# A change to a kernel

A Trainium2 kernel in Tile. Each change is traced through the code before it is run; then its result is given, and at the end why.

## The inputs

From the reference program:

~~~python
D_MODEL = 1024
BATCH = 1
SEQ = 2048
DEPTH = 1
N_MIXERS = 3
EPS = 1e-6
CONV_WIDTH = 3
E_CONV = 2 * D_MODEL
HEAD_DIM = 64
ATT_HEADS = D_MODEL // HEAD_DIM
E_ATT = ATT_HEADS * HEAD_DIM
DILATION_PATTERNS = ((128, 1), (512, 4), (2048, 16))
N_DIL_GROUPS = len(DILATION_PATTERNS)
ATT_BLOCK = 128
REL_BUCKETS = 32
REL_MAX_DIST = 2048
NEG_INF = -1e30
E_SSM = D_MODEL
SSM_GROUP = 16
SSM_GROUPS = E_SSM // SSM_GROUP
SSM_STATE = 64
DT_MIN = 0.001
DT_MAX = 0.1
kernel_name = 'hybrid_conv_dilattn_s5_adaln_trunk'
_drawn_inputs = setup_inputs
def setup_inputs(seed: int = 0) -> dict:
    key = jax.random.key(seed)
    ks = iter(jax.random.split(key, 64))
    def nrm(shape, scale):
        return jax.random.normal(next(ks), shape, jnp.float32) * scale
    D = D_MODEL
    inp = {}
    inp['x'] = nrm((BATCH, SEQ, D), 1.0)
    inp['c'] = nrm((BATCH, D), 1.0)
    inp['rel_bias'] = nrm((REL_BUCKETS, N_DIL_GROUPS * ATT_HEADS), 0.1)
    inp['final_g'] = 1.0 + nrm((D,), 0.01)
    def ada(prefix):
        inp[prefix + 'ada_w'] = nrm((D, 3 * D), 0.5 * D ** -0.5)
        inp[prefix + 'ada_b'] = nrm((3 * D,), 0.01)
    def conv_layer(prefix):
        ada(prefix)
        inp[prefix + 'w_in'] = nrm((D, 4 * E_CONV), D ** -0.5)
        inp[prefix + 'conv_w'] = nrm((CONV_WIDTH, E_CONV), CONV_WIDTH ** -0.5)
        inp[prefix + 'conv_b'] = nrm((E_CONV,), 0.01)
        inp[prefix + 'w_out'] = nrm((E_CONV, D), E_CONV ** -0.5)
    conv_layer('l0_')
    ada('l1_')
    inp['l1_w_in'] = nrm((D, (3 * N_DIL_GROUPS + 1) * E_ATT), D ** -0.5)
    inp['l1_w_out'] = nrm((E_ATT, D), E_ATT ** -0.5)
    ada('l2_')
    inp['l2_w_in'] = nrm((D, 2 * E_SSM), D ** -0.5)
    inp['l2_log_dt'] = jax.random.uniform(next(ks), (SSM_GROUPS,), jnp.float32, math.log(DT_MIN), math.log(DT_MAX))
    inp['l2_lambda_re'] = -0.5 + nrm((SSM_GROUPS, SSM_STATE), 0.01)
    inp['l2_lambda_im'] = math.pi * jnp.arange(SSM_STATE, dtype=jnp.float32)[None, :] + nrm((SSM_GROUPS, SSM_STATE), 0.01)
    inp['l2_b_re'] = nrm((SSM_GROUPS, SSM_STATE, SSM_GROUP), (2 * SSM_GROUP) ** -0.5)
    inp['l2_b_im'] = nrm((SSM_GROUPS, SSM_STATE, SSM_GROUP), (2 * SSM_GROUP) ** -0.5)
    inp['l2_c_re'] = nrm((SSM_GROUPS, SSM_GROUP, SSM_STATE), SSM_STATE ** -0.5)
    inp['l2_c_im'] = nrm((SSM_GROUPS, SSM_GROUP, SSM_STATE), SSM_STATE ** -0.5)
    inp['l2_d_skip'] = nrm((E_SSM,), 1.0)
    inp['l2_w_glu'] = nrm((E_SSM, E_SSM), E_SSM ** -0.5)
    inp['l2_b_glu'] = nrm((E_SSM,), 0.01)
    inp['l2_w_out'] = nrm((E_SSM, D), E_SSM ** -0.5)
    conv_layer('l3_')
    return inp
def setup_inputs(seed=0):
    import zlib
    import numpy as np
    out = dict(_drawn_inputs(seed))
    spreads = {}
    factors = {'final_g': 35.599, 'l0_ada_b': 5.339, 'l0_conv_b': 26.422}
    for name, (base, spread) in spreads.items():
        noise = np.random.default_rng([zlib.crc32(name.encode()), seed]).standard_normal(out[name].shape)
        drawn = base * np.exp(spread * noise) if base else spread * noise
        out[name] = jnp.asarray(drawn.astype(out[name].dtype))
    for name, factor in factors.items():
        out[name] = (out[name] * factor).astype(out[name].dtype)
    return out
~~~

## The kernel

This version passes the check below.

~~~python
from contextlib import ExitStack
import concourse.bass as bass
import concourse.tile as tile
from concourse import mybir
from concourse.masks import make_identity
from concourse._compat import with_exitstack
F32 = mybir.dt.float32
F32R = mybir.dt.float32r
AF = mybir.ActivationFunctionType
ALU = mybir.AluOpType
P = 128
EPS = 1e-6
@with_exitstack
def trunk_kernel(ctx: ExitStack, tc: tile.TileContext, x, c, final_g, ada_w, ada_b,
                 w_in, conv_w, conv_b, w_out, out):
    nc = tc.nc
    S, D = x.shape
    E = w_out.shape[0]
    CW = conv_w.shape[0]
    KD = D // P
    KH = KD // 2
    NJ = E // P
    CH = 512
    NH = 2
    SH = S // NH
    ST = CH // P
    NG = 2 * NJ
    U, GC, GB, Z = range(4)
    const = ctx.enter_context(tc.tile_pool(name="const", bufs=1))
    opp = ctx.enter_context(tc.tile_pool(name="opp", bufs=33))
    wp = ctx.enter_context(tc.tile_pool(name="wp", bufs=6))
    rawp = ctx.enter_context(tc.tile_pool(name="rawp", bufs=4))
    sp = ctx.enter_context(tc.tile_pool(name="sp", bufs=4))
    elp = ctx.enter_context(tc.tile_pool(name="elp", bufs=12))
    small = ctx.enter_context(tc.tile_pool(name="small", bufs=8))
    psum = ctx.enter_context(tc.tile_pool(name="psum", bufs=8, space=bass.MemoryType.PSUM))
    dram = ctx.enter_context(tc.tile_pool(name="dram", bufs=1, space=bass.MemoryType.DRAM))
    def bank():
        return psum.tile([P, 512], F32, name="ps", tag="ps")
    def raw(name="raw"):
        return rawp.tile([P, D], F32, name=name, tag="raw")
    def el(name):
        return elp.tile([P, CH + CW - 1], F32, name=name, tag="el")
    def op(name, dt=F32R):
        return opp.tile([P, 2, CH], dt, name=name, tag="op")
    c_sb = const.tile([P, KD], F32, name="c_sb")
    nc.sync.dma_start(c_sb, c.rearrange("b (p r) -> (b p) r", p=P))
    sc = const.tile([P, KD], F32, name="sc")
    nc.scalar.activation(sc, c_sb, AF.Silu)
    ident = const.tile([P, P], F32, name="ident")
    make_identity(nc, ident)
    ones = const.tile([P, P], F32, name="ones")
    nc.vector.memset(ones, 1.0)
    ones_r = const.tile([P, P], F32R, name="ones_r")
    nc.vector.tensor_copy(ones_r, ones)
    nhalf = const.tile([P, 1], F32, name="nhalf")
    nc.vector.memset(nhalf, -0.5)
    tails = const.tile([P, NJ, CW - 1], F32, name="tails")
    nc.vector.memset(tails, 0.0)
    scale1 = const.tile([P, KD], F32, name="scale1")
    shift = const.tile([P, KD], F32, name="shift")
    cpar = const.tile([P, NJ, CW + 1], F32, name="cpar")
    y_d = dram.tile([NJ, P, S], F32, name="y_d")
    h_d = dram.tile([2, KD, P, CH], F32, name="h_d")
    gate_d = dram.tile([2, P, 512], F32, name="gate_d")
    op_d = [None] + [dram.tile([7, KH, P, 2, CH], F32, name=f"op_d{i}") for i in range(1, 4)]
    acc_d = dram.tile([S // P, P, D], F32, name="acc_d")
    def warm_up(ps, a, n):
        for _ in range(n):
            nc.tensor.matmul(ps[:, :a.shape[1]], lhsT=a[:, :P], rhs=a, start=True, stop=True)
    def in_order(mark):
        last = {}
        for i in nc.cur_bb.bb.instructions[mark:]:
            if i.engine in last:
                tc.add_manual_dep(i, last[i.engine].name, mybir.DependencyInfo(
                    mybir.DependencyClass.NoSync, mybir.DependencyReason.DATA), reason="in_order")
            last[i.engine] = i
    def square_sum(src, scratch):
        ss = small.tile([P, 1], F32, name="ss", tag="ss")
        nc.scalar.activation(scratch, src, AF.Square, scale=float(D) ** -0.5, accum_out=ss)
        return ss
    def rstd(ss):
        ms = small.tile([P, 1], F32, name="ms", tag="ms")
        nc.gpsimd.tensor_scalar_add(ms, ss, EPS)
        rs = small.tile([P, 1], F32, name="rs", tag="rs")
        nc.gpsimd.tensor_tensor(rs, ms, nhalf, ALU.pow)
        return rs
    def load_x(ci):
        xs = []
        for t in range(ci * ST, (ci + 1) * ST):
            a = op("xn", F32)
            nc.sync.dma_start(a.rearrange("p h n -> p (h n)"), x[t * P:(t + 1) * P, :])
            xs.append(a)
        return xs
    def rstds(xs):
        return [rstd(square_sum(a, op("sq", F32))) for a in xs]
    def scale_x(xs, rss, on_act=False):
        for a, rs in zip(xs, rss):
            if on_act:
                nc.scalar.mul(a, a, rs)
            else:
                nc.vector.tensor_scalar_mul(a, a, rs)
    def turn_x(xns, k):
        tp = bank()
        for t in range(ST):
            turn_one(tp, xns, k, t)
        return tp
    def turn_one(tp, xns, k, t):
        nc.tensor.transpose(tp[:, t * P:(t + 1) * P], xns[t][:, k // KH, k % KH * P:(k % KH + 1) * P], ident)
    def make_h(a, tp, k):
        nc.scalar.activation(a, tp, AF.Identity, bias=shift[:, k:k + 1], scale=scale1[:, k:k + 1])
    def split(src, hi, lo, eng):
        nc.scalar.copy(hi, src)
        eng.tensor_sub(lo, src, hi.bitcast(F32))
    def split_op(src, eng=nc.vector):
        t = op("b")
        split(src, t[:, 0], t[:, 1], eng)
        return t
    ada_v = ada_w.rearrange("(p r) (t n) -> p r t n", p=P, t=3)
    MC = 2 * P
    AR = 2
    def mod_start(k):
        m = sp.tile([P, 2, MC], F32, name="mod", tag="sp")
        nc.gpsimd.memset(m, 0.0)
        nc.gpsimd.dma_start(m[0:1], ada_b.rearrange("(o t n) -> o t n", o=1, t=3)[:, 0:2, k * P:k * P + MC])
        return m
    def load_ada(k):
        tiles = []
        for r in range(0, KD, AR):
            a = op("ada", F32).rearrange("p r (t n) -> p r t n", t=2)
            for t in range(2):
                nc.sync.dma_start(a[:, :, t, :], ada_v[:, r:r + AR, t, k * P:k * P + MC])
            tiles.append(a)
        return tiles
    def mod_sum(m, tiles, lo, hi):
        for i, a in list(enumerate(tiles))[lo:hi]:
            for r in range(AR):
                nc.vector.scalar_tensor_tensor(m, a[:, r], sc[:, i * AR + r:i * AR + r + 1], m, ALU.mult, ALU.add)
    def mod_turn(m, tiles, k):
        ps = bank()
        cols = slice(k % 2 * P, (k % 2 + 1) * P)
        for t in range(2):
            todo = [(a[:, r, t, cols], sc[:, (KD // AR - len(tiles) + i) * AR + r:][:, :1])
                    for i, a in enumerate(tiles) for r in range(AR)] + [(m[:, t, cols], ones[:, 0:1])]
            for n, (a, b) in enumerate(todo):
                nc.tensor.matmul(ps[:, t:t + 1], lhsT=a, rhs=b, start=n == 0, stop=n == len(todo) - 1)
                if n % 2 and (t, n) != (1, len(todo) - 1):
                    yield
        nc.scalar.copy(shift[:, k:k + 1], ps[:, 0:1])
        nc.scalar.add(scale1[:, k:k + 1], ps[:, 1:2], 1.0)
        yield
    def make_gate():
        m = op("gate_m", F32).rearrange("p h n -> p (h n)")
        nc.vector.memset(m, 0.0)
        nc.sync.dma_start(m[0:1], ada_b.rearrange("(o t n) -> o t n", o=1, t=3)[:, 2, :])
        loaded = []
        for r in range(KD + 1):
            if r < KD:
                a = op("ada_g", F32).rearrange("p h n -> p (h n)")
                nc.sync.dma_start(a, ada_v[:, r, 2, :])
                loaded.append((a, r))
                yield
            if r > 0:
                a, i = loaded.pop(0)
                nc.vector.scalar_tensor_tensor(m, a, sc[:, i:i + 1], m, ALU.mult, ALU.add)
                yield
        parts = [op("m_part").rearrange("p h n -> p (h n)") for _ in range(2)]
        split(m, *parts, nc.vector)
        yield
        yield
        for h in range(2):
            ps = bank()
            for n, a in enumerate(parts):
                nc.tensor.matmul(ps, lhsT=ones_r, rhs=a[:, h * 512:(h + 1) * 512], start=n == 0, stop=n == 1)
            g = el("gate")[:, :512]
            nc.scalar.copy(g, ps)
            nc.sync.dma_start(gate_d[h], g)
            yield
    def load_conv():
        rs = []
        for h in range(E // D):
            r = op("conv", F32).rearrange("p h n -> p (h n)")
            cols = slice(h * D, (h + 1) * D)
            nc.gpsimd.dma_start(r[0:CW, :], conv_w[:, cols])
            nc.gpsimd.dma_start(r[CW:CW + 1, :], conv_b[cols].unsqueeze(0))
            rs.append(r)
        return rs
    def turn_conv(rs):
        ps = bank()
        for j in range(NJ):
            i = j % KD
            nc.tensor.transpose(ps[:, j * (CW + 1):(j + 1) * (CW + 1)], rs[j // KD][:CW + 1, i * P:(i + 1) * P],
                                ident[:CW + 1, :CW + 1])
        nc.vector.tensor_copy(cpar.rearrange("p j w -> p (j w)"), ps[:, :NJ * (CW + 1)])
    w_view = w_in.rearrange("(k p) (q j n) -> p k q j n", p=P, q=4, j=NJ)
    OPERAND = {1: "A11", 2: "A12", 3: "S4", 4: "A22", 5: "S1", 6: "S2", 7: "S3"}
    def rows(g):
        return [(q, g // 2) for q in ((GC, GB) if g % 2 else (Z, U))]
    class Weights:
        def __init__(self, hf, g):
            self.a = []
            for i in range(2):
                r = raw()
                if hf < NH:
                    q, j = rows(g)[i]
                    src = w_view[:, :, q, j, :]
                else:
                    src = y_d[(hf - NH) * KD:(hf - NH + 1) * KD, :, (2 * g + i) * P:(2 * g + i + 1) * P]
                    src = src.rearrange("j p n -> p j n")
                nc.sync.dma_start(r.rearrange("p (k n) -> p k n", k=KD), src)
                self.a.append([r[:, h * CH:(h + 1) * CH] for h in range(2)])
            self.s = {}
        def sum(self, name):
            if name[0] == "A":
                return self.a[int(name[1]) - 1][int(name[2]) - 1]
            if name in self.s:
                return self.s[name]
            (a11, a12), (a21, a22) = self.a
            if name == "S1":
                d = sp.tile([P, CH], F32, name="s1", tag="sp")
                nc.vector.tensor_add(d, a21, a22)
            elif name == "S2":
                s1 = self.sum("S1")
                d = sp.tile([P, CH], F32, name="s2", tag="sp")
                nc.vector.tensor_sub(d, s1, a11)
            elif name == "S3":
                d = a21
                nc.vector.tensor_sub(d, a11, a21)
            else:
                d = self.sum("S2")
                nc.vector.tensor_sub(d, a12, d)
            self.s[name] = d
            return d
        def operand(self, p):
            t = wp.tile([P, 2, CH], F32R, name="w", tag="w")
            split(self.sum(OPERAND[p]), t[:, 0], t[:, 1], nc.vector)
            return t
    PASSES = ((1, 0), (0, 0), (0, 1))
    EARLY = ((0, 0), (1, 0), (0, 1))
    def product(ps, w, b, first, last):
        for k in range(KH):
            for n, (i, m) in enumerate(PASSES):
                nc.tensor.matmul(ps, lhsT=w[:, i, k * P:(k + 1) * P], rhs=b[k][:, m],
                                 start=first and k == 0 and n == 0, stop=k == KH - 1 and n == 2,
                                 skip_group_check=True)
    class Mixer:
        def __init__(self, hf, j):
            self.hf, self.j = hf, j
            self.sz, self.v, self.gc, self.gb = {}, {}, {}, {}
        def finish(self):
            j = self.j
            for ci in range(2):
                v = self.v[ci]
                left = tails[:, j, :] if ci == 0 else self.v[0][:, CH:CH + 2]
                nc.gpsimd.tensor_copy(v[:, 0:2], left)
                t = el("t")[:, :CH]
                nc.scalar.activation(t, v[:, 2:], AF.Identity, bias=cpar[:, j, 3:4], scale=cpar[:, j, 2:3])
                for w in (1, 0):
                    nc.vector.scalar_tensor_tensor(t, v[:, w:CH + w], cpar[:, j, w:w + 1], t, ALU.mult, ALU.add)
                nc.gpsimd.tensor_mul(t, t, self.sz[ci])
                nc.vector.tensor_mul(t, t, self.gb[ci])
                r0 = self.hf * SH + ci * CH
                nc.sync.dma_start(y_d[j, :, r0:r0 + CH], t)
                yield
            nc.gpsimd.tensor_copy(tails[:, j, :], self.v[1][:, CH:CH + 2])
    mixers = {}
    def mixer(hf, g):
        if (hf, g // 2) not in mixers:
            mixers[hf, g // 2] = Mixer(hf, g // 2)
        return mixers[hf, g // 2]
    class Pair:
        def __init__(self, hf, g):
            self.g, self.mx = g, mixer(hf, g)
            self.ps, self.c22 = {}, None
        def target(self, p):
            name = {1: "A", 2: "A", 6: "B", 7: "D", 4: "D", 5: "C", 3: "C"}[p]
            first = name not in self.ps
            if first:
                self.ps[name] = bank()
            return self.ps[name], first
        def run(self, p, w, bops):
            ps, first = self.target(p)
            product(ps, w, bops[p], first, True)
            self.take(p, ps)
        def keep_p1(self, a, eng=None):
            self.u = a
            (eng or nc.scalar.copy)(a, self.ps["A"])
        def take_c11(self, a=None):
            mx, ps = self.mx, self.ps["A"]
            if self.g % 2 == 0:
                mx.sz[0] = el("sz")[:, :CH] if a is None else a
                nc.scalar.activation(mx.sz[0], ps, AF.Silu)
            elif a is not None:
                mx.gc[0] = a
                nc.scalar.copy(a, ps)
            else:
                nc.vector.tensor_mul(mx.v[0][:, 2:], ps, mx.v[0][:, 2:])
        def take(self, p, ps):
            mx, b = self.mx, self.g % 2
            if p == 1:
                self.keep_p1(el("u")[:, :CH])
            elif p == 6:
                nc.vector.tensor_add(self.u, ps, self.u)
            elif p in (7, 5) and self.c22 is None:
                t = el("gb" if b else "v")
                if b:
                    self.c22 = mx.gb[1] = t[:, :CH]
                else:
                    mx.v[1] = t
                    self.c22 = t[:, 2:]
                nc.vector.tensor_add(self.c22, ps, self.u)
            elif p in (7, 5):
                nc.vector.tensor_add(self.c22, ps, self.c22)
            elif p == 2:
                self.take_c11()
            elif p == 4:
                t = el("gb" if b else "v")
                if b:
                    c21 = mx.gb[0] = t[:, :CH]
                else:
                    mx.v[0] = t
                    c21 = t[:, 2:]
                nc.vector.tensor_add(c21, ps, self.u)
            else:
                nc.vector.tensor_add(self.u, ps, self.u)
                if b == 0:
                    mx.sz[1] = self.u
                    nc.scalar.activation(self.u, self.u, AF.Silu)
                else:
                    if 0 in mx.gc:
                        nc.vector.tensor_mul(mx.v[0][:, 2:], mx.gc[0], mx.v[0][:, 2:])
                    nc.vector.tensor_mul(mx.v[1][:, 2:], self.u, mx.v[1][:, 2:])
    class OutPair(Pair):
        def __init__(self, hf, g):
            self.ps = {}
            self.ts = (2 * g, 2 * g + 1)
            self.last = hf == NH + 1
            self.xa = []
            for t in self.ts:
                a = op("xa", F32)
                src = acc_d[t] if self.last else x[t * P:(t + 1) * P, :]
                nc.sync.dma_start(a.rearrange("p h n -> p (h n)"), src)
                self.xa.append(a)
        def add(self, i, h, b):
            a = self.xa[i][:, h]
            nc.vector.tensor_add(a, b, a)
        def take(self, p, ps):
            if p == 1:
                self.u = el("u")[:, :CH]
                nc.scalar.copy(self.u, ps)
            elif p == 6:
                nc.vector.tensor_add(self.u, ps, self.u)
            elif p == 7:
                self.add(1, 1, ps)
                self.add(1, 1, self.u)
            elif p == 5:
                self.add(1, 1, ps)
            elif p == 2:
                self.add(0, 0, ps)
            elif p == 4:
                self.add(1, 0, ps)
                self.add(1, 0, self.u)
                self.finish(1)
            else:
                self.add(0, 1, self.u)
                self.add(0, 1, ps)
                self.finish(0)
        def finish(self, i):
            a, t = self.xa[i], self.ts[i]
            if not self.last:
                nc.sync.dma_start(acc_d[t], a.rearrange("p h n -> p (h n)"))
                return
            parts = []
            for h in range(2):
                ss = small.tile([P, 1], F32, name="ss", tag="ss")
                nc.scalar.activation(el("sq")[:, :CH], a[:, h], AF.Square, scale=float(D) ** -0.5, accum_out=ss)
                parts.append(ss)
            nc.gpsimd.tensor_add(parts[0], parts[0], parts[1])
            rs = rstd(parts[0])
            for h in range(2):
                nc.vector.scalar_tensor_tensor(a[:, h], a[:, h], rs, fg[0][:, h], ALU.mult, ALU.mult)
                nc.sync.dma_start(out[t * P:(t + 1) * P, h * CH:(h + 1) * CH], a[:, h])
    fg = []
    ORDER = (1, 6, 7, 5, 2, 4, 3)
    EU = 3
    early = [Pair(0, g) for g in list(range(0, 2 * EU, 2)) + list(range(1, 2 * EU, 2))]
    for pr in early:
        pr.target(1)
    def load_early(k):
        r = raw()[:, :2 * EU * P]
        for i, q in enumerate((Z, GC)):
            nc.sync.dma_start(r[:, i * EU * P:(i + 1) * EU * P].rearrange("p (j n) -> p j n", j=EU),
                              w_view[:, k, q, 0:EU, :])
        return r
    def split_early(k):
        hi, lo = [wp.tile([P, 2 * EU * P], F32R, name="we", tag="w") for _ in range(2)]
        split(we.pop(k), hi, lo, nc.vector)
        wk[k] = hi, lo
    def half_block():
        ts = [op("hr", F32) for _ in range(2)]
        return [ts[k // 2][:, k % 2] for k in range(KH)]
    keep = {}
    def kept(e, name):
        if early[e].g < 2 or name == "c11" and early[e].g % 2 == 0:
            return el("keep")[:, :CH]
        if not keep.get("n", 0) % 2:
            keep["t"] = op("keep", F32)
        keep["n"] = keep.get("n", 0) + 1
        return keep["t"][:, 1 - keep["n"] % 2]
    h0, h1, t2 = [], [], []
    bops = {1: [], 2: [], 3: [], 4: [], 5: [], 6: [], 7: []}
    ada, we, wk, mods = {}, {}, {}, {}
    ON_DVE = {0: 3, 6: 2}
    def sum_mod(k, half=None):
        n = ON_DVE.get(k, KD // AR)
        lo, hi = {None: (0, n), 0: (0, n // 2), 1: (n // 2, n)}[half]
        mod_sum(mods[k], ada[k], lo, hi)
    def turn_mod(k):
        k2 = k // 2 * 2
        yield from mod_turn(mods[k2], ada[k2][ON_DVE.get(k2, KD // AR):], k)
    def turn_h0(k, new=()):
        tp = bank()
        for t in range(ST):
            turn_one(tp, x0, k, t)
            if t == 0 and k > 0:
                split_early(k)
            if t < ST - 1:
                yield
        for j in new:
            yield
            yield from turn_mod(j)
        if k % KH == 0:
            h0.extend(half_block())
        make_h(h0[k], tp, k)
        bops[1 if k < KH else 2].append(split_op(h0[k]))
        yield
    def turn_h1(k):
        tp = bank()
        for t in range(ST):
            turn_one(tp, x1, k, t)
            if t < ST - 1:
                yield
        if k % KH == 0:
            h1.extend(half_block())
        make_h(h1[k], tp, k)
        make_t(k)
        split_t(k - 1)
        yield
    def make_t(k):
        if k < KH:
            nc.vector.tensor_sub(h0[k], h1[k], h0[k])
        else:
            t2.append(el("t2")[:, :CH])
            nc.vector.tensor_sub(t2[-1], h1[k], h0[k - KH])
    def split_t(k):
        if 0 <= k < KH:
            bops[5].append(split_op(h0[k]))
        elif k >= KH:
            bops[6].append(split_op(t2[k - KH]))
    def run_all(job):
        for _ in job:
            pass
    work = [(0, g + d, p) for g in range(0, 2 * EU, 2) for p in (6, 5, 7, 4, 3) for d in range(2)]
    work += [(0, g, p) for g in range(2 * EU, NG) for p in ORDER]
    work += [(1, g, p) for g in range(NG) for p in ORDER]
    work += [(hf, g, p) for hf in (2, 3) for g in range(S // P // 2) for p in ORDER]
    sequence = list(dict.fromkeys((hf, g) for hf, g, _ in sorted(work, key=lambda w: w[:2])))
    pairs = {(0, pr.g): pr for pr in early}
    weights, ready = {}, {}
    AHEAD = 4
    def load_weights(i):
        if i < len(sequence) and sequence[i] not in weights:
            weights[sequence[i]] = Weights(*sequence[i])
    def prepare(n):
        if n >= len(work):
            return
        hf, g, p = work[n]
        i = sequence.index((hf, g))
        for d in (0, 1):
            load_weights(i + d)
        ready[n] = weights[hf, g].operand(p)
    def now(f, *args):
        f(*args)
        return
        yield
    def pause(n):
        for _ in range(n):
            yield
    mark = len(nc.cur_bb.bb.instructions)
    warm_up(early[-1].ps["A"], ones, 36)
    x0 = load_x(0)
    for k in range(0, KD, 2):
        mods[k] = mod_start(k)
    ada[0] = load_ada(0)
    we[0] = load_early(0)
    we[1] = load_early(1)
    ada[2] = load_ada(2)
    we[2] = load_early(2)
    we[3] = load_early(3)
    scale_x(x0, rstds(x0), True)
    conv = load_conv()
    first = turn_h0(0)
    for _ in range(ST - 1):
        next(first)
        warm_up(early[-1].ps["A"], ones, 3)
    sum_mod(0)
    split_early(0)
    run_all(turn_mod(0))
    run_all(first)
    run_all(turn_mod(1))
    rs1 = []
    JOBS = {
        0: lambda: [now(sum_mod, 2, 0), turn_h0(1), now(sum_mod, 2, 1)],
        1: lambda: [turn_h0(2, (2,)), turn_mod(3), now(turn_conv, conv), now(sum_mod, 4, 0)],
        2: lambda: [turn_h0(3), now(sum_mod, 4, 1), now(lambda: rs1.extend(rstds(x1[:2])))],
        3: lambda: [turn_h0(4, (4,)), turn_mod(5), now(lambda: scale_x(x1[:2], rs1[:2]))],
        4: lambda: [turn_h0(5), now(sum_mod, 6), now(lambda: rs1.extend(rstds(x1[2:]))),
                    now(lambda: scale_x(x1[2:], rs1[2:]))],
        5: lambda: [turn_h0(6, (6,)), turn_h1(0), turn_mod(7), turn_h1(1)],
        6: lambda: [turn_h0(7), turn_h1(2), turn_h1(3), turn_h1(4)],
        7: lambda: [turn_h1(5), turn_h1(6), now(prepare, 0), turn_h1(7), now(prepare, 1)],
    }
    for k in range(KD):
        if k == 0:
            ada[4] = load_ada(4)
            x1 = load_x(1)
            we[4] = load_early(4)
        elif k == 1:
            we[5] = load_early(5)
            ada[6] = load_ada(6)
        elif k == 2:
            we[6] = load_early(6)
            we[7] = load_early(7)
        elif k == 3:
            load_weights(0)
        elif k == 5:
            load_weights(1)
        jobs = JOBS[k]()
        b = bops[1 if k < KH else 2][k % KH]
        slots = [(n, e) for n in range(len(EARLY)) for e in range(2 * EU)]
        if k in (KH - 1, KH):
            slots.sort(key=lambda s: s[1])
        for n, e in slots:
            i, m = EARLY[n]
            nc.tensor.matmul(early[e].ps["A"], lhsT=wk[k][i][:, e * P:(e + 1) * P], rhs=b[:, m],
                             start=k == 0 and n == 0, stop=k % KH == KH - 1 and n == 2, skip_group_check=True)
            if k == KH - 1 and n == 2:
                early[e].keep_p1(kept(e, "p1"))
            while jobs and next(jobs[0], StopIteration) is StopIteration:
                jobs.pop(0)
        for j in jobs:
            run_all(j)
    split_t(KD - 1)
    for e, pr in enumerate(early):
        pr.take_c11(kept(e, "c11"))
    in_order(mark)
    def make_t3():
        for k in range(KH):
            nc.vector.tensor_sub(h1[k], h1[KH + k], h1[k])
            bops[7].append(split_op(h1[k]))
    def make_t4():
        for k in range(KH):
            nc.vector.tensor_sub(h0[KH + k], h0[KH + k], t2[k])
            bops[4].append(split_op(h0[KH + k]))
    def make_b22():
        for k in range(KH):
            bops[3].append(split_op(h1[KH + k]))
    def make_second():
        for ci in range(2):
            xs = load_x(2 + ci)
            yield
            yield
            for a in xs:
                scale_x([a], rstds([a]))
                yield
            yield
            for k in range(KD):
                a = el("h2")[:, :CH]
                make_h(a, turn_x(xs, k), k)
                nc.sync.dma_start(h_d[ci, k], a)
                yield
        for k in range(KH):
            (b11, b21), (b12, b22) = ab = [op("hr", F32).rearrange("p h n -> h p n") for _ in range(2)]
            for ci in range(2):
                for i in range(2):
                    nc.sync.dma_start(ab[ci][i], h_d[ci, k + i * KH])
            yield
            yield
            yield from put_operands(1, k, b11, b21, b12, b22)
    def put_operands(hf, k, b11, b21, b12, b22):
        def put(p, src):
            t = split_op(src)
            nc.sync.dma_start(op_d[hf][p - 1, k], t.bitcast(F32))
        put(1, b11)
        yield
        put(2, b21)
        yield
        put(3, b22)
        yield
        t2 = el("t2")[:, :CH]
        nc.vector.tensor_sub(b11, b12, b11)
        put(5, b11)
        yield
        nc.vector.tensor_sub(t2, b22, b11)
        put(6, t2)
        yield
        nc.vector.tensor_sub(b12, b22, b12)
        put(7, b12)
        yield
        nc.vector.tensor_sub(b21, b21, t2)
        put(4, b21)
        yield
    def make_wo():
        gate = op("gate", F32)
        nc.sync.dma_start(gate, gate_d.rearrange("h p n -> p h n"))
        for hf in (2, 3):
            for k in range(KH):
                ab = [op("wr", F32) for _ in range(2)]
                for i, a in enumerate(ab):
                    j = (hf - NH) * KD + i * KH + k
                    nc.sync.dma_start(a.rearrange("p h n -> p (h n)"), w_out[j * P:(j + 1) * P, :])
                yield
                yield
                for a in ab:
                    nc.vector.tensor_mul(a, a, gate)
                    yield
                (b11, b12), (b21, b22) = [(a[:, 0], a[:, 1]) for a in ab]
                yield from put_operands(hf, k, b11, b21, b12, b22)
    def side():
        yield from make_second()
        yield from make_gate()
    jobs = []
    for n in range(2, AHEAD):
        prepare(n)
    make_t3()
    ops = [bops, {}, {}, {}]
    last = {hf: g for hf, g in sequence}
    for n, (hf, g, p) in enumerate(work):
        prepare(n + AHEAD)
        if n == 1:
            make_t4()
        if n == 3:
            make_b22()
        if (hf, g) not in pairs:
            pairs[hf, g] = Pair(hf, g) if hf < NH else OutPair(hf, g)
        pr = pairs[hf, g]
        if (hf, g, p) == (3, 0, 1):
            fg.append(op("fg", F32))
            nc.sync.dma_start(fg[0].rearrange("p h n -> p (h n)"), final_g.partition_broadcast(P))
        pr.run(p, ready.pop(n), ops[hf])
        if (hf, g, p) == (0, 2 * EU, 1):
            jobs.append(side())
        elif (hf, g, p) == (1, 0, 1):
            jobs.append(make_wo())
        if hf < 3 and g == last[hf]:
            ops[hf + 1][p] = []
            for k in range(KH):
                t = op("b")
                nc.sync.dma_start(t.bitcast(F32), op_d[hf + 1][p - 1, k])
                ops[hf + 1][p].append(t)
        if p == ORDER[-1]:
            del pairs[hf, g]
            weights.pop((hf, g), None)
            if hf < NH and g % 2:
                jobs.insert(0, pr.mx.finish())
                del mixers[hf, g // 2]
        if n % 2 == 0 or len(jobs) > 1:
            while jobs:
                if next(jobs[0], StopIteration) is StopIteration:
                    jobs.pop(0)
                    continue
                break
    for j in jobs:
        for _ in j:
            pass
_INS = ['x', 'c', 'final_g', 'l0_ada_w', 'l0_ada_b', 'l0_w_in', 'l0_conv_w', 'l0_conv_b', 'l0_w_out']
def build(shapes):
    import concourse.bacc as _bacc
    nc = _bacc.Bacc("TRN2", target_bir_lowering=False, num_devices=1)
    args = [nc.dram_tensor(f"in_{n}_dram", shapes[n], F32, kind="ExternalInput").ap() for n in _INS]
    args[0] = args[0].rearrange("b s d -> (b s) d")
    o = nc.dram_tensor("out_0_dram", shapes['x'], F32, kind="ExternalOutput").ap()
    with tile.TileContext(nc) as tc:
        trunk_kernel(tc, *args, o.rearrange("b s d -> (b s) d"))
    return nc
def kernel(**inputs):
    import numpy as _np
    from concourse.bass_utils import run_bass_kernel_spmd as _run
    arrays = {n: _np.ascontiguousarray(inputs[n]) for n in _INS}
    nc = build({n: a.shape for n, a in arrays.items()})
    r = _run(nc, [{f"in_{n}_dram": a for n, a in arrays.items()}], core_ids=[0])
    return r.results[0]["out_0_dram"]
~~~

## The check

Each version is built for the chip and then run in the instruction-level simulator with its race detector on. The run must end, and the outputs must be finite and agree with the reference within bounds. A version can fail by a data race, a semaphore race, a deadlock, NaN or inf, wrong values, a read of memory that it has not written, or a refusal by the build. The simulator fills memory that was never written with NaN and refuses most reads of bytes that still belong to an earlier tile. Tile gives a tile its slot at its first write; tiles of one tag take their slots in the order in which the code first writes them, while other ready work may be reordered; a deadlock over slots is found when the kernel is built.

## Change 1, to the kernel above

~~~diff
--- before.py
+++ after.py
@@ -64,6 +64,7 @@
     h_d = dram.tile([2, KD, P, CH], F32, name="h_d")
     gate_d = dram.tile([2, P, 512], F32, name="gate_d")
     op_d = [None] + [dram.tile([7, KH, P, 2, CH], F32, name=f"op_d{i}") for i in range(1, 4)]
+    far_d = dram.tile([2, 2, P, CH], F32, name="far_d")
     acc_d = dram.tile([S // P, P, D], F32, name="acc_d")
     def warm_up(ps, a, n):
         for _ in range(n):
@@ -271,7 +272,7 @@
     class Pair:
         def __init__(self, hf, g):
             self.g, self.mx = g, mixer(hf, g)
-            self.ps, self.c22 = {}, None
+            self.ps, self.c22, self.far = {}, None, None
         def target(self, p):
             name = {1: "A", 2: "A", 6: "B", 7: "D", 4: "D", 5: "C", 3: "C"}[p]
             first = name not in self.ps
@@ -295,10 +296,17 @@
                 nc.scalar.copy(a, ps)
             else:
                 nc.vector.tensor_mul(mx.v[0][:, 2:], ps, mx.v[0][:, 2:])
+        def recall(self):
+            self.u, c11 = [el(name)[:, :CH] for name in ("u", "c11")]
+            nc.sync.dma_start(self.u, self.far[0])
+            nc.sync.dma_start(c11, self.far[1])
+            (self.mx.gc if self.g % 2 else self.mx.sz)[0] = c11
         def take(self, p, ps):
             mx, b = self.mx, self.g % 2
             if p == 1:
                 self.keep_p1(el("u")[:, :CH])
+                if self.far is not None:
+                    nc.sync.dma_start(self.far[0], self.u)
             elif p == 6:
                 nc.vector.tensor_add(self.u, ps, self.u)
             elif p in (7, 5) and self.c22 is None:
@@ -312,7 +320,12 @@
             elif p in (7, 5):
                 nc.vector.tensor_add(self.c22, ps, self.c22)
             elif p == 2:
-                self.take_c11()
+                if self.far is None:
+                    self.take_c11()
+                else:
+                    t = el("c11")[:, :CH]
+                    self.take_c11(t)
+                    nc.sync.dma_start(self.far[1], t)
             elif p == 4:
                 t = el("gb" if b else "v")
                 if b:
@@ -460,12 +473,17 @@
     def run_all(job):
         for _ in job:
             pass
-    work = [(0, g + d, p) for g in range(0, 2 * EU, 2) for p in (6, 5, 7, 4, 3) for d in range(2)]
-    work += [(0, g, p) for g in range(2 * EU, NG) for p in ORDER]
+    FILL = (2 * EU, 2 * EU + 1)
+    work = [(0, g, p) for g in FILL for p in (1, 2)]
+    work += [(0, g + d, p) for g in range(0, 2 * EU, 2) for p in (6, 5, 7, 4, 3) for d in range(2)]
+    work += [(0, g, p) for g in range(2 * EU, NG) for p in ORDER if g not in FILL or p > 2]
     work += [(1, g, p) for g in range(NG) for p in ORDER]
     work += [(hf, g, p) for hf in (2, 3) for g in range(S // P // 2) for p in ORDER]
     sequence = list(dict.fromkeys((hf, g) for hf, g, _ in sorted(work, key=lambda w: w[:2])))
     pairs = {(0, pr.g): pr for pr in early}
+    for g in FILL:
+        pairs[0, g] = Pair(0, g)
+        pairs[0, g].far = far_d[g - FILL[0]]
     weights, ready = {}, {}
     AHEAD = 4
     def load_weights(i):
@@ -476,9 +494,11 @@
             return
         hf, g, p = work[n]
         i = sequence.index((hf, g))
-        for d in (0, 1):
+        for d in (0, 1) if n >= 2 * len(FILL) else (0,):
             load_weights(i + d)
         ready[n] = weights[hf, g].operand(p)
+        if n < 2 * len(FILL) and p == 2:
+            del weights[hf, g]
     def now(f, *args):
         f(*args)
         return
@@ -517,8 +537,9 @@
         4: lambda: [turn_h0(5), now(sum_mod, 6), now(lambda: rs1.extend(rstds(x1[2:]))),
                     now(lambda: scale_x(x1[2:], rs1[2:]))],
         5: lambda: [turn_h0(6, (6,)), turn_h1(0), turn_mod(7), turn_h1(1)],
-        6: lambda: [turn_h0(7), turn_h1(2), turn_h1(3), turn_h1(4)],
-        7: lambda: [turn_h1(5), turn_h1(6), now(prepare, 0), turn_h1(7), now(prepare, 1)],
+        6: lambda: [turn_h0(7), turn_h1(2), turn_h1(3), now(prepare, 0), now(prepare, 1),
+                    now(load_weights, 0), turn_h1(4)],
+        7: lambda: [turn_h1(5), now(prepare, 2), now(prepare, 3), now(load_weights, 1), turn_h1(6), turn_h1(7)],
     }
     for k in range(KD):
         if k == 0:
@@ -532,9 +553,9 @@
             we[6] = load_early(6)
             we[7] = load_early(7)
         elif k == 3:
-            load_weights(0)
+            load_weights(FILL[0])
         elif k == 5:
-            load_weights(1)
+            load_weights(FILL[1])
         jobs = JOBS[k]()
         b = bops[1 if k < KH else 2][k % KH]
         slots = [(n, e) for n in range(len(EARLY)) for e in range(2 * EU)]
@@ -630,16 +651,15 @@
         yield from make_second()
         yield from make_gate()
     jobs = []
-    for n in range(2, AHEAD):
-        prepare(n)
-    make_t3()
     ops = [bops, {}, {}, {}]
     last = {hf: g for hf, g in sequence}
     for n, (hf, g, p) in enumerate(work):
         prepare(n + AHEAD)
-        if n == 1:
+        if n == 2:
+            make_t3()
+        if n == 5:
             make_t4()
-        if n == 3:
+        if n == 7:
             make_b22()
         if (hf, g) not in pairs:
             pairs[hf, g] = Pair(hf, g) if hf < NH else OutPair(hf, g)
@@ -647,8 +667,10 @@
         if (hf, g, p) == (3, 0, 1):
             fg.append(op("fg", F32))
             nc.sync.dma_start(fg[0].rearrange("p h n -> p (h n)"), final_g.partition_broadcast(P))
+        if n + 2 < len(work) and work[n + 2] in [(0, q, ORDER[1]) for q in FILL]:
+            pairs[work[n + 2][:2]].recall()
         pr.run(p, ready.pop(n), ops[hf])
-        if (hf, g, p) == (0, 2 * EU, 1):
+        if (hf, g, p) == (0, 2 * EU, ORDER[1]):
             jobs.append(side())
         elif (hf, g, p) == (1, 0, 1):
             jobs.append(make_wo())
~~~

### Trace

1. The hunks in order.
- `far_d`: new DRAM tile [2, 2, 128, 512] fp32.
- `Pair.__init__`: adds `self.far`.
- `recall`: two new `el` tiles, loaded from `far[0]` and `far[1]`; rebinds `self.u` and `mx.gc[0]` or `mx.sz[0]`.
- `take`: p == 1 stores `self.u` to `far[0]`; p == 2 writes an `el` tile and stores it to `far[1]`.
- `work`: p = 1, 2 of g = 6, 7 move to the front; `pairs` for 6, 7 are built in advance.
- `prepare`: no look-ahead load for n < 4; `weights` entry deleted after p == 2 (tags "raw", "w").
- `JOBS[6]`, `JOBS[7]`: `prepare(0..3)`, `load_weights(0)`, `load_weights(1)`.
- k == 3, 5: load weights 6, 7.
- The `prepare` loop goes; `make_t3`, `make_t4`, `make_b22` move to n = 2, 5, 7 (tag "op").
- `recall` trigger; `side()` starts at (0, 6, 6).

2. The new list. FILL = (6, 7). n = 0..3 are (6,1), (6,2), (7,1), (7,2). n = 4..13 are g = 0, 1 with p = 6, 6, 5, 5, 7, 7, 4, 4, 3, 3; n = 14..23 are g = 2, 3; n = 24..33 are g = 4, 5. n = 34..38 are g = 6 with p = 6, 7, 5, 4, 3; n = 39..43 the same for g = 7. `sequence` is sorted, so index 6 is (0, 6). `ready[0..3]` come from the JOBS and `prepare(n + 4)` starts at 4, so no entry is missing.

3. Are the `bops` lists full at first use? `bops[1]`, `bops[2]` are complete after `turn_h0(7)`; `bops[5]`, `bops[6]` after `split_t(KD - 1)`. First use of p = 7 is n = 8 (built at 2), p = 4 is n = 10 (built at 5), p = 3 is n = 12 (built at 7). `make_t4` overwrites `h0[4..7]`, whose splits already sit in `bops[2]` as separate tiles. The three builders keep their order.

4. Do in-place weight sums spoil a later operand? `S3` overwrites `a21`, `S4` overwrites `S2`. For g = 6, p = 1, 2 split only `a11` and `a12`; the entry is deleted. `prepare(28)` for (0, 5) loads index 6 afresh, and `prepare(34)` loads 7. Then p = 6 forms S1, S2; p = 7 forms S3; p = 5 reuses S1; p = 4 reads `a22`; p = 3 forms S4 from an intact `a12`. Correct.

5. PSUM start flags. n = 0 takes bank "A" with `first` true; n = 1 accumulates with `first` false onto the same tile after `keep_p1` has read it. The Trainium skill, "PSUM — Partial Sum Buffer", states that ScalarE and VectorE do not change the written-bits, that `last_mm` leaves them set, and that a synchronised read in mid-group is allowed. At n = 34, "B" is new; "D" starts at p = 7 and adds at p = 4; "C" starts at p = 5 and adds at p = 3. "A" is never touched again. Early "A" banks are released by `take_c11`, so n = 0 finds a slot.

6. The recalled values. `recall` for g = 6 fires at n = 32, for g = 7 at n = 37. `far[0]` and `far[1]` were stored at n = 0, 1 and 2, 3, through a pool tile like `h_d` and `acc_d`, each [128, 512] fully written. For g = 6, `take_c11(t)` writes Silu into `t`, so `mx.sz[0]` holds the activated value. For g = 7, `mx.gc[0] = a` is a plain copy, and at p = 3 `if 0 in mx.gc` multiplies it into `v[0]`, written at n = 37 (g = 6, p = 4). `self.u` is first read at p = 6, after recall. The mixer (0, 3) is shared by both pairs and deleted at n = 43.

7. Tag "raw", 4 slots. First writes in order: we0..we7, W6a, W6b (k = 3), W7a, W7b (k = 5), W0a, W0b (k = 6), W1a, W1b (k = 7). we[k] is released by `split_early(k)` in `turn_h0(k)`, job k − 1. W6a needs we4 gone (job 3), W6b we5, W7a at most we6, W7b at most we7 (start of job 6). W0a needs at most W6 gone. `a11`, `a12` are halves of `self.a[0]`, so W6a is released after `prepare(1)`, placed just before. W6b is never read for p = 1, 2; its only accessor is its own DMA. W1 follows `prepare(2)`, `prepare(3)` likewise. Each wait points backward in code order.

8. Tag "w", 6 slots. `wk[k]` takes two tiles, live until the matmuls of trip k end. During k = 6, `wk6` and `wk7` (from `turn_h0(7)`) hold 4; `prepare(0)` and `prepare(1)` make 6. Does `wk5` still hold? Its matmuls precede in PE order and depend on nothing later. During k = 7: `wk7`, r0, r1 hold 4, and r2, r3 take the slots of `wk6`, whose matmuls were all issued in trip 6: exactly 6. `in_order` chains ScalarE, and the split of r2 waits for trip 6's matmuls, which read `wk6` and `bops[2][2]`, both earlier. After the loop, `prepare(4)` is the fifth tile or waits on `wk7`, which trip 7 frees. Steady state holds five. No cycle.

9. Sync queue under `in_order`. `turn_h1` issues no DMA. The loads of W0 and W1 wait for ScalarE and VectorE splits written before them, and no instruction in the prologue reads W0 or W1. Nothing waits on them there.

10. Tag "el", 12 slots. At loop entry: `t2` 4; p1 kept for g = 0, 1 gives 2; c11 kept for g = 0, 2, 4 (even) and g = 1 gives 4. Total 10. n = 0 adds u (11), n = 1 adds c11 (12). Both are freed by their stores. n = 2, 3 reuse those two; the stores are issued before, but could they queue behind a blocked sync DMA? `prepare(5)` at n = 1 loads W2 ahead of the `far[1]` store, and W2 needs a raw slot held by W0 or W1.

11. Following that. In the old order `prepare(1)` for g = 1 loaded W2 equally early, with W0 and W1 filling all 4 slots, but outside `in_order` Tile gives the slot at the write and may reorder other ready work; the store is not of tag "raw". The old `prepare(1)` was even inside `in_order`, as the last sync DMA there. W0 is freed by `prepare(12)`, W2 is needed at `prepare(14)`. The `far[1]` store becomes ready long before, so the scheduler places it first. n = 5 frees `t2` through `make_t4`, dropping to 6 before v and gb tiles arrive.

12. "el" at recall. n = 32: mixer 2 holds sz0, v1, gb1, v0, gb0 (5; its u tiles are "op"), recall adds 2, and `finish` of mixer 1 ran long before. At n = 34..37 `finish` of mixer 2 drains while g = 6 adds v1, v0 and recall 2 more; peak stays under 12. `finish` starts at n = 34 and ends by n = 35 or 36, since two jobs run each trip. Count at n = 35: 5 − 3 + 2 + 1 + t: under 12.

13. Tag "op", 33 slots. At n = 2: `bops` 1, 2, 5, 6 are 16, keep tiles 3 (four p1, one c11), h0[4..7] 2, h1 4: 25; `make_t3` adds 4, frees 2; `make_t4` adds 4 (31), frees 2; `make_b22` adds 4: 33 at the peak. The same order and holdings as before, and the source tiles are already live. `side()` starts after the early pairs, as before.

14. No fault found. The riskiest new access is the reload in `recall`, ordered behind `nc.sync.dma_start(self.far[1], t)` by Tile's tracking of `far_d`; the tightest counts are "w" at 6 of 6 and "el" at 12 of 12, both freed by earlier work. The version should pass, with a slot deadlock at build as the remaining risk.

Verdict before the run: it passes the check (chance of passing: 73 in 100).

### Result

The version passed the check. It also gave the right result on a Trainium2 chip.

## Why change 1 passed

A near version deadlocked:

~~~text
DeadlockException: Deadlock detected!
Tile b_1004 (needed by I-1005, InstTensorCopy from kernel.py::113) is waiting for a slot of tag 'op' of pool 'opp' (bufs=33); all of that tag's slots are held by b_1001, b_280, b_333, b_390, b_452, b_518, b_560, b_634, b_674, b_691, b_705, b_719, b_746, b_763, b_788, b_803, b_812, b_876, b_880, b_884, b_888, b_945, b_949, b_953, b_957, b_995, b_998, hr_742, keep_513, keep_540, keep_823, keep_846, keep_904.
[cut]
~~~

From that version to this one (the hunks that bear on the fault; 2 others are left out):

~~~diff
--- before.py
+++ after.py
@@ -296,8 +297,15 @@
             else:
                 nc.vector.tensor_mul(mx.v[0][:, 2:], ps, mx.v[0][:, 2:])
+        def recall(self):
+            self.u, c11 = [el(name)[:, :CH] for name in ("u", "c11")]
+            nc.sync.dma_start(self.u, self.far[0])
+            nc.sync.dma_start(c11, self.far[1])
+            (self.mx.gc if self.g % 2 else self.mx.sz)[0] = c11
         def take(self, p, ps):
             mx, b = self.mx, self.g % 2
             if p == 1:
-                self.keep_p1(self.spare() if self.spare else el("u")[:, :CH])
+                self.keep_p1(el("u")[:, :CH])
+                if self.far is not None:
+                    nc.sync.dma_start(self.far[0], self.u)
             elif p == 6:
                 nc.vector.tensor_add(self.u, ps, self.u)
@@ -313,5 +321,10 @@
                 nc.vector.tensor_add(self.c22, ps, self.c22)
             elif p == 2:
-                self.take_c11(self.spare() if self.spare else None)
+                if self.far is None:
+                    self.take_c11()
+                else:
+                    t = el("c11")[:, :CH]
+                    self.take_c11(t)
+                    nc.sync.dma_start(self.far[1], t)
             elif p == 4:
                 t = el("gb" if b else "v")
@@ -404,6 +417,4 @@
         if early[e].g < 2 or name == "c11" and early[e].g % 2 == 0:
             return el("keep")[:, :CH]
-        return half_op()
-    def half_op():
         if not keep.get("n", 0) % 2:
             keep["t"] = op("keep", F32)
@@ -473,5 +484,5 @@
     for g in FILL:
         pairs[0, g] = Pair(0, g)
-        pairs[0, g].spare = half_op
+        pairs[0, g].far = far_d[g - FILL[0]]
     weights, ready = {}, {}
     AHEAD = 4
@@ -657,4 +668,6 @@
             fg.append(op("fg", F32))
             nc.sync.dma_start(fg[0].rearrange("p h n -> p (h n)"), final_g.partition_broadcast(P))
+        if n + 2 < len(work) and work[n + 2] in [(0, q, ORDER[1]) for q in FILL]:
+            pairs[work[n + 2][:2]].recall()
         pr.run(p, ready.pop(n), ops[hf])
         if (hf, g, p) == (0, 2 * EU, ORDER[1]):
~~~

The change computes p = 1 and 2 of g = 6, 7 at n = 0..3, but their four results are next used from n = 34 on. Where they wait decides the case. The rule comes from the code and the message: a tag deadlocks at build when it needs more than `bufs` tiles before any holder can be released.

The near version parked the four results through `spare = half_op`, two per `op("keep", F32)` tile. The message lists 27 `b`, one `hr` and five `keep`: 33. Three `keep` tiles belong to the early pairs; the other two, likely keep_846 and keep_904, are the parked ones. b_1004, likely the fourth split of `make_b22`, would be tile 34. Product p = 3 at n = 12 needs it, and the code's last read of every listed holder comes at that split or after that product.

This version writes the results to `el` tiles, stores them with `nc.sync.dma_start(self.far[0], self.u)` and `nc.sync.dma_start(self.far[1], t)`, and `recall()` reloads them at n = 32 and 37. Tag "op" then needs 28 + 1 + 3 = 32 of 33 there (counted from the code, printed by no run). Tag "el" reaches 12 of 12, and the stores free the two new tiles.

The trace in hindsight. Step 13 decided it, though step 14 left "op" out of its tightest counts.
- Step 4, "`prepare(28)` for (0, 5)": entry 28 is (0, 4, 7); `prepare(25)` reloads index 6.
- Step 7, "Each wait points backward in code order": `load_weights(FILL[0])` at k == 3 is written before `JOBS[3]` and `JOBS[4]`, whose `split_early(4)` and `split_early(5)` free the slots that W6a and W6b need. These waits point forward. The starting kernel loads two "raw" tiles at the same place.
- Step 12, "two jobs run each trip": one step of `jobs[0]` runs; `finish` ends at n = 36. "5 − 3": `v[0]` is still read at ci = 1, so 5 − 2.
- Step 13, "one c11": two (g = 3, 5) share one tile. "33 at the peak": the tile of h1[4], h1[5] is freed after the second split, so 32. "adds 4 (31)": the tile of h0[4], h0[5] is freed the same way, so `make_t4` peaks at 30.

Step 11 rested on the scheduler placing the store first; the build settles that and the slot doubt of step 14.

To carry over. When a change computes results early and uses them many steps later, find the pool tag that holds them in between, and count that tag's live tiles at its fullest point against `bufs`, including tiles whose release lies behind the instruction that needs the next slot.
